# A change to a kernel

A Trainium2 kernel in raw Bass. Each change is traced through the code before it is run; then its result is given, and at the end why.

## The inputs

From the reference program:

~~~python
D_MODEL = 1024
BATCH = 1
SEQ = 256
DEPTH = 1
HEAD_DIM = 64
N_SWA_HEADS = 8
N_SWA_KV = 2
WINDOW = 128
BLOCK = 128
N_DSA_HEADS = 4
N_IDX_HEADS = 4
IDX_DIM = 64
TOPK_MAX = 256
N_MEM_HEADS = 4
MEM_LEN = 256
N_BRANCH = 3
D_FF = 4 * D_MODEL
ROPE_THETA = 10000.0
EPS = 1e-6
SWA_WIDTH = N_SWA_HEADS * HEAD_DIM
SWA_KV_WIDTH = N_SWA_KV * HEAD_DIM
DSA_WIDTH = N_DSA_HEADS * HEAD_DIM
MEM_WIDTH = N_MEM_HEADS * HEAD_DIM
IN_SPLITS = (SWA_WIDTH, SWA_KV_WIDTH, SWA_KV_WIDTH,
             DSA_WIDTH, HEAD_DIM, HEAD_DIM,
             N_IDX_HEADS * IDX_DIM, IDX_DIM, N_IDX_HEADS,
             MEM_WIDTH, N_BRANCH * D_MODEL)
D_IN = sum(IN_SPLITS)
DEPTH_2 = 2
N_A_LAYERS = DEPTH_2 // 2
N_B_LAYERS = DEPTH_2 - N_A_LAYERS
DN_ALPHA = (2.0 * DEPTH_2) ** 0.25
DN_BETA = (8.0 * DEPTH_2) ** -0.25
LN_EPS = 1e-5
FFN_DIM = int(math.ceil(8 * D_MODEL / 3 / 256)) * 256
SGU_HIDDEN = 4 * D_MODEL
SGU_HALF = SGU_HIDDEN // 2
SGU_GROUPS = 8
SGU_CHUNK = 128
N_HEADS = 16
def setup_inputs(seed=0):
    out = dict(first_inputs(seed))
    for name, value in second_inputs(seed + 1).items():
        if name != "x":
            out[name + "_2"] = value
    return out
def setup_inputs(seed=0):
    import zlib
    import numpy as np
    out = dict(_drawn_inputs(seed))
    spreads = {}
    factors = {'g_mix': 3.291,
     'b_gate': 8.0,
     'sinks': 23.624,
     'g_mem': 8.0,
     'g_mlp': 3.131,
     'g_final': 2.758,
     'rel_table_2': 4.062,
     'sgu_ln_g_2': 8.0,
     'sgu_ln_b_2': 51.02,
     'sgu_b_s_2': 4.737,
     'cmp_b1_2': 22.891}
    for name, (base, spread) in spreads.items():
        noise = np.random.default_rng([zlib.crc32(name.encode()), seed]).standard_normal(out[name].shape)
        drawn = base * np.exp(spread * noise) if base else spread * noise
        out[name] = jnp.asarray(drawn.astype(out[name].dtype))
    for name, factor in factors.items():
        out[name] = (out[name] * factor).astype(out[name].dtype)
    return out
~~~

## The kernel

This version passes the check below. Parts that the changes do not touch are left out, as marked.

~~~python
from contextlib import ExitStack
import numpy as np
import concourse.bass as bass
from concourse import mybir
F32 = mybir.dt.float32
I32 = mybir.dt.int32
BF16 = mybir.dt.bfloat16
F32R = mybir.dt.float32r
ACT = mybir.ActivationFunctionType
ALU = mybir.AluOpType
AX = mybir.AxisListType
P = 128
S = 256
NB = S // P
D = 1024
KT = D // P
HD = 64
UNIT = 2048
UC = UNIT // KT
# ... lines 20 to 29 left out
C_QS, C_KS, C_VS, C_QD, C_KD, C_VD, C_QI, C_KI, C_WI, C_QM, C_GATE = (
# ... lines 31 to 33 left out
LAST_WIDE = C_QM - 4 * UC
N_IDX = 4
TOPK = min(256, S // 4)
T_QS, T_KS, T_QD, T_KD, T_QI, T_KI, T_QM, N_QKT = 0, 4, 5, 7, 8, 10, 11, 13
N_TURN = T_QM
R_COLS = T_QM * P
MLP_CHUNKS = 4 * D // UC
FFN = 2816
FFN_CHUNKS = FFN // UC
# ... lines 43 to 68 left out
def plan_units():
    u = [("proj", i) for i in range(N_PROJ)] + [("memkv", i) for i in range(2)]
    u += [("gate", i) for i in range(12)]
# ... lines 72 to 80 left out
            out += [("w1", f, c), ("w3", f, c), ("w2", f, c - 1)]
        return out + [("w2", f, FFN_CHUNKS - 1)]
    u += ffn(0)
    u += [("sv", i) for i in range(8)] + [("su", i) for i in range(8)] + [("so", i) for i in range(8)]
    u += ffn(1)
    u += [("kv", i) for i in KV_ORDER]
    u += ffn(2)
    u += [("qg", 0)] + [("q", i) for i in range(4)] + [("wo", i) for i in range(4)]
# ... lines 89 to 94 stand in the diff
        ("G", 7, 1), ("V", 2), ("G", 8, 0), ("S", 3, 1), ("G", 8, 1), ("G", 9, 0), ("G", 9, 1), ("T", 3), ("G", 10, 0),
        ("V", 3), ("G", 10, 1), ("G", 11, 0), ("G", 11, 1)]
ACT1 = [("G", 1, 0), ("G", 1, 1), ("R", "gate", 4), ("G", 2, 0), ("E", 0), ("G", 2, 1), ("R", "gate", 5), ("G", 3, 0),
        ("T", 0), ("E", 1), ("G", 3, 1), ("R", "gate", 6), ("G", 4, 0), ("O", 0), ("G", 4, 1), ("T", 1), ("E", 2),
        ("R", "gate", 7), ("G", 5, 0), ("G", 5, 1), ("O", 1), ("R", "gate", 8), ("N", 2), ("G", 6, 0),
        ("G", 6, 1), ("T", 2), ("R", "gate", 9), ("G", 7, 0), ("G", 7, 1), ("O", 2), ("R", "gate", 10), ("G", 8, 0), ("E", 3),
        ("G", 8, 1), ("R", "gate", 11), ("G", 9, 0), ("G", 9, 1), ("T", 3), ("G", 10, 0), ("R", "pswa", 0), ("O", 3),
        ("G", 10, 1), ("R", "pswa", 1), ("G", 11, 0), ("G", 11, 1), ("R", "pdm", 0)]
def plan_tiles():
# ... lines 104 to 108 left out
    def shared_norm(n, tiles):
        return half_norm(n, 0) + [("n", n, 1, 0), tiles[0], ("n", n, 1, 1), tiles[1]]
# ... lines 111 to 117 left out
        out = []
        for s in steps:
            if s[0] == "G":
                out += [("g", 2 * s[1] + s[2])]
            elif s[0] == "T":
                out += [("T", s[1], p) for p in range(4)]
        return out
# ... lines 125 to 131 stand in the diff
    names += [("ma", 2, 0), ("hm", 0), ("hm", 1), ("rel",), ("ma", 2, 1)]
    names += [("ma", c, f) for c in range(3, MLP_CHUNKS) for f in range(2)]
    names += ffn(0)
    names += shared_norm(4, [("sv", 0, b) for b in range(NB)])
    names += [("sv", g, b) for g in range(1, 4) for b in range(NB)]
    names += [("su", i) for i in range(15)] + [("mix", i) for i in range(2)] + [("su", 15)]
    names += [("mix", i) for i in range(2, 16)]
# ... lines 139 to 154 left out
    held, out, turn = [0] * 8, {}, 0
    begun = {}
    for seq, name in enumerate(names):
        if name[0] == "n" and name[1] in (3, 4, 5, 6, 8) and name[2:] == (0, 0):
            f = {n: f for f, n in TOK.items()}.get(name[1])
            tiles = {4: ("sv", 0), 6: ("kv",)}.get(name[1], ("f", f, 0))
            for tile in (name, tiles + (0,), ("n", name[1], 0, 1), tiles + (1,)):
                begun[tile], turn = turn % 4, turn + 1
# ... lines 163 to 170 left out
        elif name[0] == "spread":
# ... lines 172 to 186 left out
        elif name in (("pt", N_PAIR - 2, 3), ("pt", N_PAIR - 1, 2)):
            bank, turn = (turn + 1) % 4, turn + 1
        elif name in (("ov", N_PAIR - 2), ("pt", N_PAIR - 1, 3)):
            bank, turn = (turn - 1) % 4, turn + 1
        else:
            bank, turn = turn % 4, turn + 1
# ... lines 193 to 209 left out
def plan_split_slots():
    slots, turn = [], 0
    for name in SPLIT_NAMES:
# ... lines 213 to 216 left out
        else:
            slots.append(turn % SPLIT)
            turn += 1
# ... lines 220 to 223 left out
def by_token(name):
    if name[0] in ("w1", "w3"):
        return name[1] in TOK and name[2] == 0
    return name[0] == "sv" or name[0] == "proj" and name[1] < WIDE_PROJ or name in (("mu", 0), ("mu", 1), ("kv", KV_ORDER[0]), ("kv", KV_ORDER[1]))
# ... lines 228 to 240 left out
def width(name):
    if name in (("proj", WIDE_PROJ - 2), ("proj", WIDE_PROJ - 1)):
        return 4 * LAST_WIDE
    return KT * (3 * NH if name == ("qg", 0) else UC)
# ... lines 245 to 272 left out
for _s in MIX1:
# ... lines 274 to 283 left out
def two_blocks(nc, t, out):
    ctx = ExitStack()
    with ctx:
# ... lines 287 to 306 left out
        gain_rows = sb("gain_rows", [P, 2, D])
        gain_bc, bias_bc = gain_rows[:, 0, :], gain_rows[:, 1, :]
# ... lines 309 to 316 left out
        with nc.sbuf_tensor("arena", [P, ARENA], F32) as arena:
# ... lines 318 to 333 left out
        mv = sb("mv", [P, NB, 2])
# ... lines 335 to 357 left out
        def take(at, *shape, of=None):
            n = int(np.prod(shape))
            a = (arena if of is None else of)[:, at[0]:at[0] + n]
# ... lines 361 to 367 left out
        prob_early = [a.rearrange("p (k s) -> p k s", k=8)
                      for a in (xn_flat, gain_rows[:].rearrange("p b d -> p (b d)"))]
        idx_tmp = xn_flat[:, 0:S]
        at = [0]
        mem_rows = gain_rows[:]
# ... lines 373 to 382 left out
        at = [2 * KT * S]
        rel_rows = take(at, NH)[0:33]
        onehot = take(at, N_REL)[0:33]
        rel_out = take(at, N_REL)
        rel_wide = take(at, P)[0:33]
        at = [2 * KT * S]
        proj = take(at, NB, C_GATE)
        qkT = take(at, N_QKT, S)
        rope_tmp = qkT[:].rearrange("p a s -> p (a s)")[:, 0:4 * NB * 10 * 32].rearrange(
            "p (x b h e) -> p x b h e", x=4, b=NB, h=10)
        memT = take([at[0]], KT, S)
        gate_rest = take(at, 6, S)
        kmT = take(at, 2, S)
        vm = take(at, NB, S)
        isc = take(at, NB, S)
        maskD = take(at, NB, S)
        def gate_tile(i):
            return gate_rest[:, i, :] if i < 6 else shared_rows[:, (i - 6) * S:(i - 5) * S]
        both_hT = (hT_hi, hT_lo)
        both_two = (two[:, 0], two[:, 1])
# ... lines 403 to 446 left out
        tile_done = sem("tile_done")
# ... lines 448 to 461 left out
        angle_ready, trig_ready = sem("angle_ready"), sem("trig_ready")
        roped_ready = sem("roped_ready")
# ... lines 464 to 488 left out
        dve_step, act_step, pool_step = sem("dve_step"), sem("act_step"), sem("pool_step")
# ... lines 490 to 494 left out
        def tile_copied(eng, name):
            eng.wait_ge(tile_read[TILES[name][0]], TILES[name][1] + 1)
# ... lines 497 to 518 left out
            def link(ins):
                ins.then_inc(step, 1)
                count[0] += 1
                eng.wait_ge(step, count[0])
# ... lines 523 to 525 left out
        def attention(n):
            tiles = []
            if n < 2:
                for h in range(8):
# ... lines 530 to 532 left out
                    tiles.append((qkT[part, T_QS + j, n * P:(n + 1) * P], qkT[part, T_KS, 0:w], w,
                                  mask_swa[:, S - w:S], 0.125, sinks[:, h:h + 1],
                                  [proj[:, k, C_VS + kv * HD:C_VS + (kv + 1) * HD] for k in range(n + 1)],
                                  64 * (h % 2), (h // 2) * P))
            else:
                for b in range(NB):
                    for h in (0, 2, 1, 3):
                        part = slice(64 * (h % 2), 64 * (h % 2) + 64)
                        qs = slice(b * P, (b + 1) * P)
                        o = (64 * (h % 2), (h // 2) * S + b * P)
                        if n == 2:
                            tiles.append((qkT[part, T_QM + h // 2, qs], kmT[part, h // 2, :], S, zeros[:, :], 0.125,
                                          GONE, [vm[:, k, h * HD:(h + 1) * HD] for k in range(NB)], *o))
                        else:
                            w = P * (b + 1)
                            tiles.append((qkT[part, T_QD + h // 2, qs], qkT[part, T_KD, 0:w], w, maskD[:, b, 0:w],
                                          0.125, GONE,
                                          [proj[:, k, C_VD:C_VD + HD] for k in range(b + 1)], *o))
            return tiles
# ... lines 552 to 572 left out
        def _(sp):
            def up(w, c0, n=UC):
                return w.rearrange("(k p) c -> p k c", p=P)[:, :, c0:c0 + n]
            def wide(w, c0, half, n=2 * UC):
# ... lines 577 to 585 left out
            def source(name):
                kind, i = name[0], name[-1]
                return {
                    "proj": lambda: wide(w_in, i // 2 * 2 * UC, i % 2, width(name) // 4) if i < WIDE_PROJ else up(w_in, C_QM),
                    "memkv": lambda: up(t["w_mem_kv"][0], i * UC),
                    "gate": lambda: up(w_in, C_GATE + i * UC),
                    "pswa": lambda: t["w_proj_swa"][0].rearrange("(k p) c -> p k c", p=P)[:, :, i * 512:(i + 1) * 512],
                    "wout": lambda: down(t["w_out"][0], i),
                    "mu": lambda: up(t["w_mlp_in"][0], i * UC) if i > 1 else wide(t["w_mlp_in"][0], 0, i),
                    "md": lambda: down(t["w_mlp_out"][0], i),
                    "w1": lambda: w1[name[1]][:, :, i * UC:(i + 1) * UC],
                    "w3": lambda: w3[name[1]][:, :, i * UC:(i + 1) * UC],
                    "w2": lambda: w2[name[1]][i],
                    "sv": lambda: wide(t["sgu_w_in_2"][0], SGU + i // 2 * 2 * UC, i % 2),
                    "su": lambda: up(t["sgu_w_in_2"][0], i * UC),
                    "so": lambda: down(t["sgu_w_out_2"][0], i),
                    "kv": lambda: up(t["kv_w_2"], i * UC),
                    "qg": lambda: up(t["nsa_w_qg_2"][0], D, 48),
                    "q": lambda: up(t["nsa_w_qg_2"][0], i * UC),
                    "wo": lambda: down(t["nsa_w_o_2"][0], i),
                }[kind]()
            def wide_pair(name):
                if name[0] == "kv":
                    return [(t["kv_w_2"], i * UC) for i in KV_ORDER[0:2]], KV_ORDER.index(name[1])
                f = name[1]
                return [(t[w][f // 2, f % 2], 0) for w in ("ffn_w1_2", "ffn_w3_2")], ("w1", "w3").index(name[0])
            def load(name):
# ... lines 613 to 621 left out
                if from_two_places(name):
                    pair, half = wide_pair(name)
                    for j, (w, c0) in enumerate(pair):
                        sp.dma_start(ring[:, u % SLOTS, :].rearrange("p (k c) -> p k c", k=4)[:, :, j * UC:(j + 1) * UC],
                                     wide(w, c0, half, UC)).then_inc(arrived[u % SLOTS], 16)
# ... lines 627 to 634 left out
            def load_loop(first, turns, sources, between=None):
                u, q = UNITS[first], SPLITS[first]
                load(first)
                if between:
                    between()
# ... lines 640 to 649 left out
            def column(w, c):
                return lambda i: w[:, :, bass.ds(sp.snap(i * (c[0] * UC) + c[1] * UC), UC)]
# ... lines 652 to 673 left out
            def load_piece(j):
                u, k0, k1 = PIECES[j]
                dst = ring[:, u, k0 * 2 * UC:k1 * 2 * UC].rearrange("p (k c) -> p k c", k=k1 - k0)
                sp.dma_start(dst, source(("proj", u))[:, k0:k1, :]).then_inc(arrived[u] if k1 == 4 else piece_in[j], 16)
# ... lines 678 to 687 left out
            load(("proj", 3))
# ... lines 689 to 691 left out
            for i in range(4, N_PROJ):
                load(("proj", i))
            sp.dma_start(memT, t["memT"]).then_inc(memT_in, 16)
            sp.dma_start(mem_rows, t["mem"][0].rearrange("(b p) d -> p b d", p=P)).then_inc(mem_in, 16)
            some("memkv", 2)
            some("gate", 12)
# ... lines 698 to 733 left out
        def _(pe):
# ... lines 735 to 753 left out
            def turn(o, a, n=P):
# ... lines 755 to 843 left out
            def first_units(n, units, tiles):
# ... lines 845 to 848 left out
                def lows_made(b, h):
                    tile_copied(pe, ("n", n, b, h))
                o = {}
                have(units[0])
                o[0] = open_tile(tiles[0])
# ... lines 854 to 867 left out
                o[1] = open_tile(tiles[1])
# ... lines 869 to 881 left out
            def turn_rows(n, b, h):
# ... lines 883 to 888 left out
                for k in range(4):
                    ins = turn(o[:, k * P:(k + 1) * P], rows[:, b, (h * 4 + k) * P:(h * 4 + k + 1) * P])
# ... lines 891 to 913 left out
            def some(u, b, w, a, ks=range(4), stop=False):
                return wide_products(o[b], ("proj", u), u % 2, b, w, a, ks, stop)
            def piece(j):
# ... lines 917 to 929 left out
                    some(u, b, 0, 1, ks)
                if last:
                    have(("proj", u))
                else:
                    pe.wait_ge(piece_lo, piece_at(j))
                for b in range(NB):
                    ins = some(u, b, 1, 0, ks, stop=u == 1)
# ... lines 937 to 947 stand in the diff
                    if u % 2:
                        ins.then_inc(tile_done, 1)
                owed[0] += 1
            def spread(i):
                pe.wait_ge(diag_ready, i + 1)
                place = open_tile(("spread", i))
                for b in range(NB):
                    ins = mm(place[:, b * P:(b + 1) * P], ones[:, :], diag[:, i, b, :], True, True)
                    settle(ins)
                ins.then_inc(tile_done, 1)
            pe.wait_ge(ones_made, 1)
            for j, (u, _, k1) in enumerate(PIECES):
# ... lines 960 to 967 stand in the diff
            have(("proj", WIDE_PROJ))
            for f in range(2):
                place = open_tile(("qm", f))
                up_T_split(place[:, 0:S], parts(("proj", WIDE_PROJ), KT), f * P, P).then_inc(tile_done, 1)
            owed[0] += 1
            pe.wait_ge(mem_lo, KT)
            have(("memkv", 0))
            for f in range(2):
                o = open_tile(("mk", f))
                up_T_split(o[:, 0:S], parts(("memkv", 0), KT), f * P, P, both_two).then_inc(tile_done, 1)
            owed[0] += 1
            spread(1)
            have(("memkv", 1))
            for b in range(NB):
                o = open_tile(("mv", b))
                up_tok_split(o[:, 0:S], parts(("memkv", 1), KT), S, b, both_two).then_inc(tile_done, 1)
            owed[0] += 1
            def gate(i, f):
                have(("gate", i))
                o = open_tile(("g", 2 * i + f))
                up_T_split(o[:, 0:S], parts(("gate", i), KT), f * P, P).then_inc(tile_done, 1)
# ... lines 989 to 1007 stand in the diff
                    pe.wait_ge(score_read[n % 3], n // 3)
                return score_banks[n % 3]
            def index_scores(half):
                tiles = [open_pair(("I", 2 * half + a)) for a in range(2)]
                for b in range(NB):
                    w = P * (b + 1)
                    for a in range(2):
                        part = slice(64 * a, 64 * a + 64)
                        ins = mm(tiles[a][:, b * S:b * S + w], qkT[part, T_QI + half, b * P:(b + 1) * P],
                                 qkT[part, T_KI, 0:w], True, True)
                        if b:
                            ins.then_inc(score_done, 1)
                        else:
                            settle(ins)
            def score_pairs(n, half):
                tiles = attention(n)
                pairs = both(n, half)
                o = [open_pair((n, p)) for p in pairs]
                for a in range(2):
                    for p, bank in zip(pairs, o):
                        q, k, w = tiles[2 * p + a][:3]
# ... lines 1029 to 1033 left out
            def turn_probs(n, p):
                tiles = attention(n)
# ... lines 1036 to 1040 left out
                for a in range(2):
                    for k in range(tiles[2 * p + a][2] // P):
                        ins = turn(o[:, (a * 2 + k) * P:(a * 2 + k + 1) * P],
# ... lines 1044 to 1046 left out
            def values(n, pairs):
                tiles = attention(n)
                if pairs[0] == 0 and n:
                    pe.wait_ge(o_read, n)
                for p in pairs:
                    tile_copied(pe, ("T", n, p))
                if len(pairs) == 1:
                    order = [(pairs[0], a, k) for k in range(n + 1) for a in range(2)]
                else:
                    order = [(p, a, k) for a in range(2) for k in range(tiles[2 * pairs[0]][2] // P) for p in pairs]
                for p, a, k in order:
                    _, _, w, _, _, _, v, part, col = tiles[2 * p + a]
# ... lines 1059 to 1065 left out
            def batch(step):
                what, n = step
                if what == "T":
                    for p in range(4):
                        turn_probs(n, p)
                elif n < 2:
                    for p in range(4):
                        values(n, (p,))
# ... lines 1074 to 1080 stand in the diff
                    score_pairs(*s[1:])
                elif s[0] == "G":
                    gate(*s[1:])
                else:
                    batch(s)
            pe.wait_ge(o_read, 4)
            for j in range(KT // 2):
                have(("pswa", j // 2))
# ... lines 1089 to 1104 left out
            def split_in_turn(first, k, i, tiles):
                q = SPLITS[first] + k
                pe.wait_ge(split_ready, i * BODY + (AHEAD + q + 1))
                return [r.rearrange("p (k c) -> p k c", k=tiles) for r in halves(q + BODY, UNIT)]
            def mlp(n):
                def turn_hidden(c):
                    for b in range(NB):
                        tile_copied(pe, ("m", b))
                    o = open_tile(("hm", c))
                    for ft in range(2):
                        for b in range(NB):
                            ins = turn(o[:, ft * S + b * P:ft * S + (b + 1) * P],
# ... lines 1117 to 1154 left out
                tile_copied(pe, ("rel",))
# ... lines 1156 to 1169 left out
            def ffn(f, between=None):
# ... lines 1171 to 1180 left out
                def first_by_features():
                    have(("w1", f, 0))
                    tiles = []
                    for ft in range(2):
                        tiles.append(open_tile(("f", f, 0, ft)))
                        up_T_split(tiles[ft][:, 0:S], parts(("w1", f, 0), KT), ft * P, P)
                    owed[0] += 1
                    between(0)
                    have(("w3", f, 0))
                    for ft in range(2):
                        up_T_split(tiles[ft][:, S:2 * S], parts(("w3", f, 0), KT), ft * P, P).then_inc(tile_done, 1)
                    owed[0] += 1
                    between(1)
                def turn_hidden():
                    for b in range(NB):
                        tile_copied(pe, ("f", f, 0, b))
                    o = open_tile(("ht", f))
                    for ft in range(2):
                        for b in range(NB):
                            ins = turn(o[:, ft * S + b * P:ft * S + (b + 1) * P], hid_tok[:, b, ft * P:(ft + 1) * P])
# ... lines 1201 to 1207 left out
                def chunk(c):
# ... lines 1209 to 1212 left out
                    elif c == 0:
                        between(2)
                    have(("w3", f, c + 1))
                    up_unit("a3", c + 1, parts(("w3", f, c + 1), KT))
                    if c == 0 and f not in TOK:
                        for m in range(2):
                            tile_copied(pe, ("ch", 1, m))
# ... lines 1220 to 1286 left out
            for s in KV_ORDER[2:]:
                have(("kv", s))
                tiles = [open_tile(("kT", s, f)) for f in range(2)]
                for f in range(2):
                    up_T_split(tiles[f][:, 0:S], parts(("kv", s), KT), f * P, P).then_inc(tile_done, 1)
# ... lines 1292 to 1304 left out
            def turn_compressed(s):
                tile_copied(pe, ("cr", s))
# ... lines 1307 to 1320 left out
            for m in range(2):
                tile_copied(pe, ("ch", 0, m))
# ... lines 1323 to 1329 left out
            for m in range(2):
                tile_copied(pe, ("ch", 1, m))
# ... lines 1332 to 1366 left out
            for b in range(NB):
                tile_copied(pe, ("n", 7, b, 0))
# ... lines 1369 to 1374 left out
            for b in range(NB):
                tile_copied(pe, ("n", 7, b, 1))
# ... lines 1377 to 1384 left out
            def gate_rows():
                tile_copied(pe, ("qg",))
                o = open_tile(("qt",))
                for b in range(NB):
                    ins = turn(o[:, b * 3 * NH:(b + 1) * 3 * NH], nsa_gT[:, b * P:(b + 1) * P], 3 * NH)
                    settle(ins)
                ins.then_inc(tile_done, 1)
            def pair_scores(i, b):
                if b == 0:
                    tile_copied(pe, ("q", i))
# ... lines 1395 to 1406 left out
            def compressed_scores(c):
                for i in range(4 * c, 4 * c + 4):
                    tile_copied(pe, ("q", i))
# ... lines 1410 to 1416 left out
            def compressed_probs(c):
                o = open_tile(("ct", c))
                pe.wait_ge(pc_ready, c + 1)
                for g in range(2):
                    for b in range(NB):
                        ins = turn(o[:, (g * NB + b) * P:(g * NB + b + 1) * P],
# ... lines 1423 to 1425 left out
            def pair_probs(i):
                for p in range(4):
                    o = open_tile(("pt", i, p))
                    pe.wait_ge(probs_ready, 4 * i + p + 1)
                    for br in range(2):
                        for k in range(p // 2 + 1):
                            ins = turn(o[:, (br * 2 + k) * P:(br * 2 + k + 1) * P],
# ... lines 1433 to 1435 left out
            def pair_values(i):
                tile_copied(pe, ("ct", i // 4))
                for p in range(4):
                    tile_copied(pe, ("pt", i, p))
                o = open_tile(("ov", i))
                g = i // 2
                heads = [o[64 * hh:64 * hh + 64, 0:S] for hh in range(2)]
                for hh in range(2):
                    r = (2 * i + hh) % 4
                    settle(mm(heads[hh], vc[:, g, r * HD:(r + 1) * HD], pcT[:, g, :], True, False))
                for br in range(2):
                    for hh in range(2):
                        mm(heads[hh][:, P:S], vv[:, br * NB + 1, g, :], probT[:, 2 + hh, br, 1, :], False, False)
                for br in range(2):
                    for hh in range(2):
                        ins = mm(heads[hh], vv[:, br * NB, g, :], probT[:, hh:4:2, br, 0, :], False, br == 1)
# ... lines 1452 to 1458 left out
            for name in (("kT", 2, 1), ("kT", 4, 1), ("kv", 1), ("ck",), ("cv",)):
                tile_copied(pe, name)
# ... lines 1461 to 1493 left out
            tile_copied(pe, ("ov", N_PAIR - 4))
# ... lines 1495 to 1506 left out
        def _(act):
            link = chained(act, act_step)
            act.dma_start(colv[:], t["cols"]).then_inc(cols_in, 16)
            act.dma_start(ring[:, 0, 0:2 * UC], t["w_in"][0][0:P, 0:2 * UC]).then_inc(piece_in[0], 16)
            def round_unit(name, i=None, offset=0):
                u, q = UNITS[name] + offset, SPLITS[name] + offset
                n = width(name)
                free = split_free(name) if i is None else i * BODY + (u - SPLIT + 1)
                act.wait_ge(arrived[u % SLOTS], (0 if i is None else i * (16 * BODY // SLOTS)) + arrival(u))
                if i is not None or free:
                    act.wait_ge(unit_used, free)
                if name == ("wout", 3):
                    act.wait_ge(unit_used, UNITS[("pdm", 1)] + 1)
                elif name == ("so", 7):
                    act.wait_ge(hid_ready, MLP_CHUNKS + FFN_CHUNKS + 8)
                act.activation(halves(q if i is None else q + BODY, n)[0], ring[:, u % SLOTS, 0:n],
                               ACT.Copy).then_inc(hi_ready, 1)
            def round_next(name, k):
                round_unit(ORDER[UNITS[name] + k])
            def deviation(n, b):
                act.wait_ge(var_ready, NB * n + b + 1)
                src = msq[:, b:b + 1] if n < 4 else mv[:, b, 1:2]
# ... lines 1529 to 1537 left out
            def scale_second_half(n):
# ... lines 1539 to 1543 left out
                link(act.activation(minus_mean[:], mv[:, 0, 0:1], ACT.Copy, scale=-1.0))
# ... lines 1545 to 1547 left out
            def shared_norm(n, between, following, then=None):
# ... lines 1549 to 1552 left out
                round_unit(between)
# ... lines 1554 to 1571 left out
            def round_piece(j):
                u, k0, k1 = PIECES[j]
                hi, _ = halves(u, UNIT)
                cols = slice(k0 * 2 * UC, k1 * 2 * UC)
                act.wait_ge(arrived[u] if k1 == 4 else piece_in[j], 16)
                act.activation(hi[:, cols], ring[:, u, cols], ACT.Copy).then_inc(hi_ready if k1 == 4 else piece_hi, 1)
            def copy_proj(g, b):
                n = width(("proj", 2 * g)) // 4
                act.wait_ge(diag_ready, 1)
                copy_streams(("p", g, b), proj[:, b, g * 2 * UC:g * 2 * UC + n], n, rstd[:, b:b + 1])
            def rows_deviation(n, b):
                act.wait_ge(mem_in if n else x_in[b], 16)
                act.activation(squares, (mem_rows if n else resid)[:, b, :], ACT.Square, scale=1.0 / 32.0,
                               accum_out=msq[:, b:b + 1]).then_inc(var_ready, 1)
                deviation(n, b)
            act.wait_ge(cols_in, 16)
            for j, (u, k0, k1) in enumerate(PIECES):
                if u < 2:
                    for k in range(4 * u + k0, 4 * u + k1):
                        if k in COLUMN_STARTS:
                            act.wait_ge(xT_in[COLUMN_STARTS.index(k)], 16)
                        round_columns(hT_hi, xT, k, V_GX, x_hi)
                round_piece(j)
            round_unit(("proj", 3))
# ... lines 1596 to 1610 stand in the diff
            ahead = ORDER[UNITS[("memkv", 0)]:]
            round_unit(ahead.pop(0))
            for b in range(NB):
                rows_deviation(1, b)
            for b in range(NB):
                copy_proj(2, b)
            round_unit(ahead.pop(0))
            act.wait_ge(h_scaled, 1)
            act.wait_ge(unit_used, UNITS[("proj", WIDE_PROJ)] + 1)
# ... lines 1620 to 1624 left out
            for b in range(NB):
                copy_streams(("mv", b), vm[:, b, :], S, rstd_mem[:, b:b + 1])
            round_unit(("gate", 2))
            def gate(i, f):
                f += 2 * i
                o = tile_ready(act, ("g", f))
                row = (f % 8) * N_VEC + V_BG + f // 8
                act.activation(in_order(gate_tile(f)), from_streams(o[:, 0:S]), ACT.Tanh, scale=0.5,
# ... lines 1633 to 1642 stand in the diff
                act.wait_ge(neg_ready, n + 1)
                if n < 2:
                    act.activation(sink_exp[:, m], sink_in[:, m], ACT.Exp)
                for k, tile in enumerate(attention(n)):
                    if (n, k) == (3, 4):
                        act.wait_ge(neg_ready, n + 2)
                    s = probs_of(n)[:, k, 0:tile[2]]
# ... lines 1650 to 1659 left out
            def copy_probs(n):
                tiles = attention(n)
                for p in range(4):
# ... lines 1663 to 1665 left out
                    w = tiles[2 * p][2]
# ... lines 1667 to 1674 left out
            for s in ACT1:
                if s[0] == "G":
                    gate(*s[1:])
# ... lines 1678 to 1727 left out
            def ffn(f, following, between=None):
                first = ("w1", f, 1)
                def silu(c, ft):
# ... lines 1731 to 1738 left out
                    else:
                        tile_copied(act, ("a1", f, c, ft))
# ... lines 1741 to 1758 left out
                else:
                    round_unit(first)
                    between(0)
                    silu(0, 0)
                    silu(0, 1)
                    between(1)
                    round_next(first, 1)
                    round_next(first, 2)
                    between(2)
# ... lines 1768 to 1793 left out
            def gelu_v(g, b):
                o = tile_ready(act, ("sv", g, b))
                act.activation(in_order(vtok[:, b, g * 2 * UC:(g + 1) * 2 * UC]), from_streams(o[:, :]),
# ... lines 1797 to 1806 left out
            for i in range(8):
# ... lines 1808 to 1811 left out
                if i == 1:
                    for b in range(NB):
                        act.wait_ge(sgu_var, b + 1)
                        act.activation(sd[:, b:b + 1], mv[:, b, 1:2], ACT.Sqrt, bias=eps[:, 1:2]).then_inc(sgu_sd, 1)
# ... lines 1816 to 1831 left out
            for s in KV_ORDER[2:]:
                for f in range(2):
                    copy_streams(("kT", s, f), keys(key_slot[s], 0)[:, f, :])
                tile_copied(act, ("kT", s, 1))
# ... lines 1836 to 1973 left out
            act.activation(minus_mean[:], mv[:, 1, 0:1], ACT.Copy, scale=-1.0).then_inc(mean_negated, 1)
# ... lines 1975 to 1982 left out
        def _(dve):
# ... lines 1984 to 2005 left out
            def low_unit(name, i=None, offset=0):
                u, q = UNITS[name] + offset, SPLITS[name] + offset
                dve.wait_ge(hi_ready, (0 if i is None else i * BODY) + (q + 1))
                if i is None and SPLIT_NAMES[q - 1] in BY_POOL:
                    dve.wait_ge(split_ready, AHEAD + q)
                n = width(name)
                hi, lo = halves(q if i is None else q + BODY, n)
                dve.tensor_tensor(lo, ring[:, u % SLOTS, 0:n], hi.bitcast(F32), ALU.subtract).then_inc(split_ready, 1)
            def low_next(name, k):
                low_unit(ORDER[UNITS[name] + k])
            def begin_low(name):
                u, q = UNITS[name], SPLITS[name]
                dve.wait_ge(hi_ready, q + 1)
                n = BEGUN_BY_DVE[name] * UC
# ... lines 2020 to 2024 left out
            def low_piece(j):
# ... lines 2026 to 2030 left out
                hi, lo = (r[:, k0 * 2 * UC:k1 * 2 * UC] for r in halves(u, UNIT))
                dve.tensor_tensor(lo, ring[:, u, k0 * 2 * UC:k1 * 2 * UC], hi.bitcast(F32), ALU.subtract
# ... lines 2033 to 2040 left out
            def factor_ready(i):
                o = tile_ready(dve, ("spread", i))
                link(dve.tensor_copy(factor[:, i, :], o[:, 0:S]))
                dve.sem_inc(frees(("spread", i)), 1)
            def by_spread(i, dst, name):
                o = tile_ready(dve, name)
                dve.tensor_tensor(in_order(dst), from_streams(o[:, 0:S]), in_order(factor[:, i, :]),
                                  ALU.mult).then_inc(frees(name), 1)
# ... lines 2049 to 2061 left out
            def statistics(n, b):
                ins = dve.bn_aggr(mv[:, b, :], stats[:, b, 0:2, :])
                if n < 4:
                    link(ins)
                    ins = dve.scalar_tensor_tensor(out=msq[:, b:b + 1], in0=mv[:, b, 0:1], scalar=mv[:, b, 0:1],
                                                   in1=mv[:, b, 1:2], op0=ALU.mult, op1=ALU.add)
# ... lines 2068 to 2070 left out
            def make_rows(n, b, h):
# ... lines 2072 to 2076 left out
                else:
                    if h == 0:
                        dve.wait_ge(var_ready, NB * n + b + 1)
                    link(dve.scalar_tensor_tensor(out=d, in0=r, scalar=mv[:, b, 0:1], in1=gain_bc[:, cols],
# ... lines 2081 to 2102 left out
            def shared_norm(n, between):
# ... lines 2104 to 2115 left out
                if n == 2:
                    low_unit(between)
                low_turned(n, 1, 1)
                if n != 2:
                    low_unit(between)
            dve.memset(ones[:], 1.0).then_inc(ones_made, 1)
            dve.wait_ge(cols_in, 16)
            half_bias = colv[:, 0:KT * N_VEC]
            dve.tensor_scalar(half_bias, half_bias, 0.5, None, ALU.mult).then_inc(cols_ready, 1)
            for j, (u, k0, k1) in enumerate(PIECES):
                if u < 2:
                    for k in range(4 * u + k0, 4 * u + k1):
                        dve.wait_ge(x_hi, k + 1)
                        low_columns(hT_hi, hT_lo, xT, k, V_GX, x_lo)
# ... lines 2130 to 2138 stand in the diff
                ins = dve.scalar_tensor_tensor(out=xT[:, k, :], in0=xT[:, k, :], scalar=colv[:, V_GX + k:V_GX + k + 1],
# ... lines 2140 to 2145 stand in the diff
                sin, cos = (trig[:, i].unsqueeze(2).to_broadcast([P, NB, nh, 32]) for i in range(2))
                tmp = [rope_tmp[:, i, :, 0:nh, :] for i in range(4)]
                dve.tensor_tensor(tmp[0], x1, cos, ALU.mult)
                dve.tensor_tensor(tmp[1], x2, sin, ALU.mult)
                dve.tensor_tensor(tmp[2], x2, cos, ALU.mult)
                link(dve.tensor_tensor(tmp[3], x1, sin, ALU.mult))
                for half, (a, b, op) in enumerate(((0, 1, ALU.subtract), (2, 3, ALU.add))):
                    for h0, n, dst in places:
                        ins = dve.tensor_tensor(dst[:, :, :, half * 32:half * 32 + 32], tmp[a][:, :, h0:h0 + n, :],
                                                tmp[b][:, :, h0:h0 + n, :], op)
                return ins
# ... lines 2157 to 2188 stand in the diff
                    n = PAIRS[("I", h)]
                    dve.wait_ge(score_done, n + 1)
                    o = score_banks[n % 3]
                    for b in range(NB):
                        w = P * (b + 1)
                        s = isc[:, b, 0:w]
                        ins = dve.tensor_scalar(idx_tmp[:, 0:w] if h else s, o[:, b * S:b * S + w], 0.0,
# ... lines 2196 to 2214 left out
            def maxima(n, half):
                m = prob_place(n)
                if half == 0 and prob_held(n) is not None:
                    dve.wait_ge(tile_done, TILES[("T", prob_held(n), 3)][2] + 1)
                tiles = attention(n)
                for p in both(n, half):
# ... lines 2221 to 2223 left out
                    for a in range(2):
                        k = 2 * p + a
                        _, _, w, addend, scale, first = tiles[k][:6]
# ... lines 2227 to 2255 left out
                        ins.then_inc(prob_ready, 1)
            def low_out(n):
                dve.wait_ge(o_rounded, n + 1)
                hi, src = out_place(n, 0)
                lo, _ = out_place(n, 1)
                dve.tensor_tensor(lo, src, hi.bitcast(F32), ALU.subtract).then_inc(o_read, 1)
            dve.wait_ge(fills, 1)
# ... lines 2263 to 2269 stand in the diff
            maxima(0, 1)
            low_unit(("gate", 3))
            maxima(1, 0)
            normalize(0)
            low_unit(("gate", 4))
            maxima(1, 1)
            low_unit(("gate", 5))
# ... lines 2277 to 2280 left out
            low_unit(("gate", 6))
            select(0)
            normalize(2)
            low_unit(("gate", 7))
            low_out(1)
            low_unit(("gate", 8))
            select(1)
            maxima(3, 0)
            low_unit(("gate", 9))
            maxima(3, 1)
            low_unit(("gate", 10))
            low_out(2)
            normalize(3)
            low_unit(("gate", 11))
# ... lines 2295 to 2305 left out
            tile_copied(dve, ("g", 7))
# ... lines 2307 to 2312 left out
            tile_copied(dve, ("g", 23))
# ... lines 2314 to 2336 left out
            def mlp():
                first = ("mu", 1)
                def hidden(c, i=None):
                    t0, t2, t6 = (0, 0, 0) if i is None else (i * MLP_BODY, i * 2, i * BODY)
                    x = c % MLP_BODY
                    for f in range(2):
                        b, held, seq = TILES[("ma", c if i is None else MLP_BODY + c, f)]
                        if i is not None:
# ... lines 2345 to 2353 left out
                def last_hidden():
# ... lines 2355 to 2357 left out
                    for f in range(2):
# ... lines 2359 to 2362 left out
                        tile_copied(dve, name)
# ... lines 2364 to 2374 left out
                def low_hidden(c):
# ... lines 2376 to 2380 left out
                    tile_copied(dve, ("hm", c))
# ... lines 2382 to 2411 left out
            def ffn(f, following):
# ... lines 2413 to 2422 left out
                def low_hidden():
# ... lines 2424 to 2428 left out
                    tile_copied(dve, ("ht", f))
                    dve.sem_inc(hid_ready, 1)
                def add_tile(kind, c, ft, i=None):
                    b, held, seq = TILES[(kind, f, c if i is None else FFN_BODY + c, ft)]
                    t2, t8 = (0, 0) if i is None else (i * 2, i * 4 * FFN_BODY)
                    if i is not None:
# ... lines 2435 to 2455 left out
                def hidden(c, ft, i=None):
                    t4, t6 = (0, 0) if i is None else (i * 2 * FFN_BODY, i * BODY)
# ... lines 2458 to 2468 left out
                def first_hidden(ft):
# ... lines 2470 to 2477 left out
                    tile_copied(dve, ("f", f, 0, ft))
# ... lines 2479 to 2536 left out
            def v_stats(b):
                tile_copied(dve, ("sv", 3, b))
# ... lines 2539 to 2541 left out
                dve.bn_aggr(mv[:, b, :], stats[:, b, :, :]).then_inc(sgu_var, 1)
# ... lines 2543 to 2548 left out
            for b in range(NB):
                dve.wait_ge(sgu_sd, b + 1)
                link(dve.reciprocal(rstd[:, b:b + 1], sd[:, b:b + 1]))
                link(dve.tensor_scalar(vtok[:, b, :], vtok[:, b, :], mv[:, b, 0:1], rstd[:, b:b + 1],
# ... lines 2553 to 2560 left out
            def gated(i):
                if i >= MLP_BODY:
                    dve.wait_ge(unit_used, UNITS[("so", i - MLP_BODY)] + 1)
                for ft in (2 * i, 2 * i + 1):
                    tile_copied(dve, ("su", ft))
# ... lines 2566 to 2570 left out
                    tile_copied(dve, ("mix", ft))
# ... lines 2572 to 2593 left out
            for s in range(2):
                tile_copied(dve, ("kT", s, 1))
# ... lines 2596 to 2623 left out
            def pair_maxima(i, b):
                m = i % PROBS
                if b == 0 and pair_held(i) is not None:
# ... lines 2627 to 2636 left out
            def compressed_maxima(c):
# ... lines 2638 to 2645 left out
                tile_copied(dve, ("cs", c))
# ... lines 2647 to 2675 left out
            def low_attended(i):
# ... lines 2677 to 2680 left out
                tile_copied(dve, ("ov", i))
# ... lines 2682 to 2695 left out
            tile_copied(dve, ("qt",))
# ... lines 2697 to 2733 left out
            dve.bn_aggr(mv[:, 0, :], stats[:, 0, 0:2, :]).then_inc(var_ready, 1)
# ... lines 2735 to 2737 left out
            dve.scalar_tensor_tensor(out=last_shift[:, 0:1], in0=mv[:, 0, 0:1], scalar=-1.0, in1=rstd[:, 0:1],
                                     op0=ALU.mult, op1=ALU.mult).then_inc(last_scale, 1)
            def centre(b, h):
                cols = slice(h * 512, (h + 1) * 512)
                link(dve.scalar_tensor_tensor(out=resid[:, b, cols], in0=resid[:, b, cols], scalar=mv[:, b, 0:1],
# ... lines 2743 to 2753 left out
            dve.bn_aggr(mv[:, 1, :], stats[:, 1, 0:2, :]).then_inc(var_ready, 1)
# ... lines 2755 to 2763 left out
        def _(pool):
            link = chained(pool, pool_step)
            def rest_of_low(name):
                q, u = SPLITS[name], UNITS[name]
                n = BEGUN_BY_DVE[name] * UC
# ... lines 2769 to 2818 left out
            tile_copied(pool, ("rel",))
# ... lines 2820 to 2926 left out
~~~

## The check

Each version is built for the chip and then run in the instruction-level simulator with its race detector on. The run must end, and the outputs must be finite and agree with the reference within bounds. A version can fail by a data race, a semaphore race, a deadlock, NaN or inf, wrong values, a read of memory that it has not written, or a refusal by the build. The simulator fills memory that was never written with NaN and refuses most reads of bytes that still belong to an earlier tile.

## Change 1, to the kernel above

~~~diff
--- before.py
+++ after.py
@@ -89,6 +89,7 @@
     u += ffn(3)
     return u
 N_PAIR = NH // 2
+TURN_FIRST, TURN_LAST = (4, 5, 3), (0, 1, 2)
 MIX1 = [("I", 0), ("G", 1, 0), ("I", 1), ("G", 1, 1), ("S", 0, 0), ("G", 2, 0), ("S", 0, 1), ("G", 2, 1), ("S", 1, 0),
         ("G", 3, 0), ("S", 1, 1), ("T", 0), ("G", 3, 1), ("G", 4, 0), ("V", 0), ("S", 2, 0), ("G", 4, 1), ("S", 2, 1),
         ("T", 1), ("G", 5, 0), ("G", 5, 1), ("V", 1), ("S", 3, 0), ("G", 6, 0), ("G", 6, 1), ("T", 2), ("G", 7, 0),
@@ -125,7 +126,7 @@
     names += [("p", 0, b) for b in range(NB)] + [("spread", 0)] + [("p", 1, b) for b in range(NB)]
     names += [("p", 2, b) for b in range(NB)] + [("qm", f) for f in range(2)]
     names += [("mk", f) for f in range(2)] + [("spread", 1)] + [("mv", b) for b in range(NB)]
-    names += [("g", 0)] + [("turn", i) for i in range(-(-N_TURN // 2))] + [("g", 1)]
+    names += [("g", 0), ("g", 1)] + [("turn", i) for i in TURN_FIRST + TURN_LAST]
     names += mix(MIX1)
     names += [("mw", j) for j in range(KT // 2)] + [("mg", ft) for ft in range(KT)]
     names += shared_norm(2, [("m", 0), ("m", 1)])
@@ -937,11 +938,13 @@
                     if u == 1 and last:
                         ins.then_inc(tile_done, 1)
                 owed[0] += last
-            def whole(u):
+            def whole(u, between=None):
                 pe.wait_ge(hi_ready, u + 1)
                 for b in range(NB):
                     some(u, b, 0, 0)
                     some(u, b, 0, 1)
+                if between is not None:
+                    between()
                 have(("proj", u))
                 for b in range(NB):
                     ins = some(u, b, 1, 0, stop=u % 2 == 1)
@@ -960,8 +963,7 @@
                 if u == 2 and k1 < 4:
                     o = [open_tile(("p", 1, b)) for b in range(NB)]
                 piece(j)
-            spread(0)
-            whole(3)
+            whole(3, lambda: spread(0))
             o = [open_tile(("p", 2, b)) for b in range(NB)]
             whole(4)
             whole(5)
@@ -989,19 +991,17 @@
                 owed[0] += f
             pe.wait_ge(h_lo, 1)
             gate(0, 0)
-            pe.wait_ge(roped_ready, 1)
-            for i in range(-(-N_TURN // 2)):
+            gate(0, 1)
+            def turn_roped(tiles):
+                for i in tiles:
+                    turn_pair_of_tiles(i)
+            def turn_pair_of_tiles(i):
                 o = open_tile(("turn", i))
                 for j in range(2 * i, min(2 * i + 2, N_TURN)):
                     for b in range(NB):
                         ins = turn(o[:, ((j % 2) * NB + b) * P:((j % 2) * NB + b + 1) * P], roped[:, b, j * P:(j + 1) * P])
                         settle(ins)
                 ins.then_inc(tile_done, 1)
-            gate(0, 1)
-            for i in range(-(-N_TURN // 2)):
-                tile_copied(pe, ("turn", i))
-            for name in ("qm", "mk", "mv"):
-                tile_copied(pe, (name, 1))
             def open_pair(key):
                 n = PAIRS[key]
                 if n >= 3:
@@ -1074,7 +1074,19 @@
                 else:
                     for half in range(2):
                         values(n, both(n, half))
-            for s in MIX1:
+            pe.wait_ge(roped_ready, 1)
+            turn_roped(TURN_FIRST)
+            for i in TURN_FIRST[0:2]:
+                tile_copied(pe, ("turn", i))
+            index_scores(0)
+            pe.wait_ge(roped_ready, 2)
+            turn_roped(TURN_LAST)
+            for s in MIX1[1:]:
+                if s[0] == "S" and s[1:] == (0, 0):
+                    for i in TURN_FIRST[2:] + TURN_LAST:
+                        tile_copied(pe, ("turn", i))
+                    for name in ("qm", "mk", "mv"):
+                        tile_copied(pe, (name, 1))
                 if s[0] == "I":
                     index_scores(s[1])
                 elif s[0] == "S":
@@ -1596,15 +1608,15 @@
             act.wait_ge(angle_ready, 1)
             act.activation(trig[:], ang[:, 2:4], ACT.Sin).then_inc(trig_ready, 1)
             load_table(ACT.Sqrt)
-            for b in range(NB):
-                rows_deviation(0, b)
+            rows_deviation(0, 0)
             round_unit(("proj", 4))
+            rows_deviation(0, 1)
             for b in range(NB):
                 copy_proj(0, b)
             round_unit(("proj", 5))
+            round_unit(("proj", 6))
             for b in range(NB):
                 copy_proj(1, b)
-            round_unit(("proj", 6))
             act.wait_ge(memT_in, 16)
             for k in range(KT):
                 round_columns(two[:, 0], memT, k, V_GM, mem_hi)
@@ -1633,10 +1645,10 @@
                                bias=colv[:, row:row + 1]).then_inc(frees(("g", f)), 1)
             act.wait_ge(cols_ready, 1)
             gate(0, 0)
-            for i in range(-(-N_TURN // 2)):
+            gate(0, 1)
+            for i in TURN_FIRST + TURN_LAST:
                 n = min(2, N_TURN - 2 * i)
                 copy_tile(("turn", i), qkT[:, 2 * i:2 * i + n, :].rearrange("p a s -> p (a s)"), n * S)
-            gate(0, 1)
             round_unit(("gate", 3))
             def exps(n):
                 m = prob_place(n)
@@ -2130,9 +2142,9 @@
                 low_piece(j)
             angles()
             low_unit(("proj", 3))
+            low_unit(("proj", 4))
             dve.wait_ge(ident_made, 1)
             rows_factor(0)
-            low_unit(("proj", 4))
             factor_ready(0)
             dve.wait_ge(x_lo, KT)
             for k in range(KT):
@@ -2140,6 +2152,7 @@
                                                in1=factor[:, 0, :], op0=ALU.mult, op1=ALU.mult)
             ins.then_inc(h_scaled, 1)
             low_unit(("proj", 5))
+            low_unit(("proj", 6))
             def rope(c0, nh, places):
                 v = proj[:, :, c0:c0 + nh * HD].rearrange("p b (h e) -> p b h e", e=HD)
                 x1, x2 = v[:, :, :, 0:32], v[:, :, :, 32:64]
@@ -2157,32 +2170,34 @@
             def heads(tile, n):
                 return roped[:, :, tile * P:tile * P + n * HD].rearrange("p b (h e) -> p b h e", e=HD)
             qs = roped[:, :, 0:4 * P].rearrange("p b (j v e) -> p b j v e", j=4, v=2)
-            dve.wait_ge(trig_ready, 1)
-            for b in range(NB):
-                tile_copied(dve, ("p", (C_VS - 1) // (2 * UC), b))
-            link(rope(C_QS, 10, [(0, 4, qs[:, :, :, 0, :]), (4, 4, qs[:, :, :, 1, :]), (8, 2, heads(T_KS, 2))]))
-            low_unit(("proj", 6))
             for k in range(KT):
                 dve.wait_ge(mem_hi, k + 1)
                 low_columns(two[:, 0], two[:, 1], memT, k, V_GM, mem_lo)
             low_unit(("memkv", 0))
             rows_factor(1)
-            low_unit(("memkv", 1))
+            for f in range(2):
+                by_spread(0, qkT[:, T_QM + f, :], ("qm", f))
+            dve.wait_ge(trig_ready, 1)
             for b in range(NB):
                 tile_copied(dve, ("p", (C_VD - 1) // (2 * UC), b))
             kd = heads(T_KD, 2)
             link(rope(C_QD, 5, [(0, 4, heads(T_QD, 4)), (4, 1, kd[:, :, 0:1]), (4, 1, kd[:, :, 1:2])]))
+            low_unit(("memkv", 1))
+            factor_ready(1)
             for f in range(2):
-                by_spread(0, qkT[:, T_QM + f, :], ("qm", f))
+                by_spread(1, kmT[:, f, :], ("mk", f))
             dve.wait_ge(h_hi, 1)
             dve.tensor_tensor(hT_lo.rearrange("p k s -> p (k s)"), xn_flat, hT_hi.rearrange("p k s -> p (k s)").bitcast(F32),
                               ALU.subtract).then_inc(h_lo, 1)
             low_unit(("gate", 0))
             ki = heads(T_KI, 2)
             rope(C_QI, 5, [(0, 4, heads(T_QI, 4)), (4, 1, ki[:, :, 0:1]), (4, 1, ki[:, :, 1:2])]).then_inc(roped_ready, 1)
-            factor_ready(1)
-            for f in range(2):
-                by_spread(1, kmT[:, f, :], ("mk", f))
+            low_unit(("gate", 1))
+            dve.wait_ge(roped_ready, 1)
+            for b in range(NB):
+                tile_copied(dve, ("p", (C_VS - 1) // (2 * UC), b))
+            rope(C_QS, 10, [(0, 4, qs[:, :, :, 0, :]), (4, 4, qs[:, :, :, 1, :]), (8, 2, heads(T_KS, 2))]).then_inc(roped_ready, 1)
+            dve.wait_ge(roped_ready, 2)
             link(dve.tensor_scalar(wsc[:], proj[:, :, C_WI:C_WI + N_IDX], N_IDX ** -0.5 * HD ** -0.5, None, ALU.mult))
             def index():
                 for h in range(N_IDX):
@@ -2263,7 +2278,6 @@
             dve.wait_ge(sink_ld, 16)
             dve.wait_ge(const_in, 16)
             dve.wait_ge(unit_used, UNITS[("memkv", 1)] + 1)
-            low_unit(("gate", 1))
             low_unit(("gate", 2))
             index()
             maxima(0, 0)
~~~

### Trace

1. The hunks, in order.
 - `TURN_FIRST, TURN_LAST = (4, 5, 3), (0, 1, 2)` is added.
 - `plan_tiles` puts `("g", 1)` before the turns and orders the turns 4,5,3,0,1,2. This touches PSUM banks and tile counts.
 - PE `whole` gains `between`; `spread(0)` now sits inside `whole(3)`.
 - PE runs `gate(0, 1)` before the turns, and the turn loop becomes a function.
 - PE waits `roped_ready` 1, turns 4,5,3, runs `index_scores(0)`, waits `roped_ready` 2, then turns 0,1,2. The waits for the remaining copies move to just before `("S", 0, 0)`.
 - ACT interleaves `rows_deviation(0, 1)` with unit 4 and rounds unit 6 before `copy_proj(1, b)`.
 - ACT runs `gate(0, 1)` first, then copies the turns in the new order into `qkT`.
 - DVE runs `low_unit` 4 before `rows_factor(0)`, and unit 6 early.
 - DVE now ropes in the order QD, QI (increment), QS (increment). The kmT, qm and `memkv` work moves around them.
 - DVE's `low_unit(("gate", 1))` moves up to just before the QS rope.

2. Tile plan against PE order. The plan has `g 0, g 1, turn 4, 5, 3, 0, 1, 2`, then the mix. PE opens gate(0,0), gate(0,1), turns 4,5,3, index pair 0, turns 0,1,2, then `MIX1[1:]`. ACT reads g0, g1, then 4,5,3,0,1,2. Index pairs use `score_banks`, apart from the `turn % 4` banks, and `("I", 0)` is still the first pair. The orders agree on all three engines for the rotating banks.

3. Does `spread(0)` inside `whole(3)` break an accumulation? It is planned as its own tile between p0 and p1, while unit 3 accumulates into the p1 tiles. Previously it ran between units 2 and 3, with those tiles also open. It now runs between matmuls that have no stop, but its first write goes to a different tile. The bank lines for `spread` are left out. Within the printed plan it closes.

4. Could the early split work deadlock? DVE's `low_unit(("proj", 4))` needs `hi_ready` 5. ACT rounds unit 4 after `rows_deviation(0, 0)`. That call's `deviation` waits only for `var_ready`, which ACT's own Square increments. DVE then makes `rows_factor(0)`, which gives `diag_ready` 1, and `copy_proj(0, b)` proceeds. ACT rounds unit 4 before `copy_proj(0, b)` in both versions, so its slot wait gains no new dependency on that copy. Unit 6 is rounded before `copy_proj(1, b)`; `split_free` is left out, but the printed p2 tiles follow p1 in the rotation and need no p1 copy. No cycle is visible.

5. The mem chain on DVE. `by_spread(0, ..., ("qm", f))` needs proj 6, whose low part now comes earlier. `factor_ready(1)` needs PE's `spread(1)`, which follows the mk tiles; those need `memkv` 0, already lowered. kmT shares columns with `memT`: `memT` is taken at `[at[0]]` with 8*256 = 2048 columns, and gate_rest 1536 + kmT 512 fill the same 2048. DVE's `low_columns` reads of `memT` come after `mem_hi`, hence after ACT's reads, and before the kmT writes. The mk matmuls need `mem_lo` to reach KT, and `by_spread(1, ...)` waits for the mk tile. That closes it.

6. Are the sources of the three ropes present? QD and QI wait for the copies of p group `(C_VD - 1) // 512`. QS waits for group `(C_VS - 1) // 512`; C_VS = 512 + 128 = 640, so group 1, columns through 1023. These waits cover the reads. PE's first turns read `roped` columns of tiles 8,9 / 10 / 6,7. T_QD..T_KD is 5..7 and T_QI..T_KI is 8..10, so after `roped_ready` 1 tiles 6 to 10 hold finished values. Tile 5 is in turn 2, a last turn. The split of turns matches `roped`.

7. Where do the rope's temporaries live? `rope_tmp = qkT[:].rearrange("p a s -> p (a s)")[:, 0:4 * NB * 10 * 32]`: 4*2*10*32 = 2560 fp32 columns of `qkT`, 256 per tile, hence qkT tiles 0 to 9. Plane x covers 640 columns: plane 0 is 0-639, plane 1 is 640-1279, plane 2 is 1280-1919, plane 3 is 1920-2559. The QS rope has nh = 10, so it writes all of every plane.

8. Who else writes those columns then? DVE increments `roped_ready` to 1 with the QI rope, lowers gate 1, waits `roped_ready` 1, waits for the p group 1 copies, and starts QS: `dve.tensor_tensor(tmp[0], x1, cos, ALU.mult)` through `tmp[3]`. PE passes `pe.wait_ge(roped_ready, 1)` and turns 4, 5, 3. ACT runs `copy_tile(("turn", i), qkT[:, 2 * i:2 * i + n, :]...)`. For i = 4, n = 2: tiles 8 and 9, columns 2048-2559, inside plane 3. For i = 5: tile 10, columns 2560-2815, outside. For i = 3: tiles 6 and 7, columns 1536-2047, inside planes 2 and 3.

9. Does anything order the two? ACT's copy follows PE's `tile_done`, which follows `roped_ready` 1. DVE's QS rope also follows only `roped_ready` 1 and old p copies, plus `hi_ready` for gate 1, which ACT's remaining rounding gives without waiting for the turn copies: in ACT's printed order `round_unit(("gate", 2))` already precedes `gate(0, 0)`. ACT waits for no second `roped_ready`. DVE waits for no turn copy before QS. In the removed order all three ropes preceded the single `roped_ready` increment, and that kept the scratch and the copies apart. Two engines now write qkT columns 2048-2559 with no edge, and DVE also reads its temporaries from there.

10. Is there a reader too? `index_scores(0)` multiplies `qkT[part, T_QI + 0, ...]`, tile 8, with `T_KI`, tile 10, after the copies of turns 4 and 5 only. DVE's `tmp[3]` may write tile 8 before, during or after that read. The Trainium skill's architecture page states that the engines run in parallel and synchronise only through semaphores, and that unsynced access to the same memory is a hazard. If the rope lands after the copy, QI data is replaced by products of the swa queries and tile 9 is spoiled too. Tiles 0 to 5 are safe, since turns 0,1,2 come after `roped_ready` 2.

11. Later places. `wsc` is computed after `roped_ready` 2 and is linked. `index()` follows `low_unit(("gate", 2))` as before. The remaining waits before `("S", 0, 0)` cover turns 3,0,1,2, qm, mk and mv before attention reads them. Index half 1 reads tiles 9 and 10, whose turn copies were already waited for.

12. Ranking. The missing edge between the QS rope's scratch and ACT's copies of turns 4 and 3 exists on every schedule, so the race detector should meet it first. Wrong values would only be the consequence. The forecast is a data race in SBUF on qkT tiles 6 to 9.

Verdict before the run: it fails with a data race (chance of passing: 4 in 100).

### Result

The version failed with a data race.

~~~text
RaceCondition: Single-core race (core 0)
WRITE(arena) without proper synchronization with prior op WRITE(arena) which is DVE instruction #92, but this WRITE is only synchronized with DVE instructions through #87.
Prior Instruction I-9575 : DVE TensorTensor out=[dt.float32@arena_set+9480:[[14496, 128], [1, 640]]] in=[dt.float32@arena_set+4096:[[14496, 128], [1732, 2], [64, 10], [1, 32]], dt.float32@trig_set:[[128, 128], [32, 2], [0, 10], [1, 32]]] op=AluOpType.mult  update:S[dve_step]++1
Current Instruction I-7993 : ACT Activation wait:S[tile_done]>=17 out=[dt.float32@arena_set+9608:[[14496, 128], [1, 512]]] in=[dt.float32@bank0_set:[[512, 128], [1, 512]], 0, 1, 0] func=ActivationFunctionType.Copy  update:S[tile_read0]++1
~~~

## Trying a fix

Steps 7 to 9 found this fault. DVE #92 writes `tmp[3]` of the QS rope at arena 9480-10119, plane 3; ACT's copy of turn 4 writes 9608-10119, `qkT` tiles 8 and 9, knowing DVE only through #87. The scratch must stay inside tiles 0 to 5, copied after `roped_ready` 2.

~~~diff
--- before.py
+++ after.py
@@ -390,6 +390,6 @@
         proj = take(at, NB, C_GATE)
         qkT = take(at, N_QKT, S)
-        rope_tmp = qkT[:].rearrange("p a s -> p (a s)")[:, 0:4 * NB * 10 * 32].rearrange(
-            "p (x b h e) -> p x b h e", x=4, b=NB, h=10)
+        rope_tmp = qkT[:].rearrange("p a s -> p (a s)")[:, 0:4 * NB * 6 * 32].rearrange(
+            "p (x b h e) -> p x b h e", x=4, b=NB, h=6)
         memT = take([at[0]], KT, S)
         gate_rest = take(at, 6, S)
@@ -2197,5 +2197,6 @@
             for b in range(NB):
                 tile_copied(dve, ("p", (C_VS - 1) // (2 * UC), b))
-            rope(C_QS, 10, [(0, 4, qs[:, :, :, 0, :]), (4, 4, qs[:, :, :, 1, :]), (8, 2, heads(T_KS, 2))]).then_inc(roped_ready, 1)
+            link(rope(C_QS, 4, [(0, 4, qs[:, :, :, 0, :])]))
+            rope(C_QS + 4 * HD, 6, [(0, 4, qs[:, :, :, 1, :]), (4, 2, heads(T_KS, 2))]).then_inc(roped_ready, 1)
             dve.wait_ge(roped_ready, 2)
             link(dve.tensor_scalar(wsc[:], proj[:, :, C_WI:C_WI + N_IDX], N_IDX ** -0.5 * HD ** -0.5, None, ALU.mult))
~~~

Six heads take 4*2*6*32 = 1536 columns, exactly tiles 0 to 5, which ACT fills only from turns made after `roped_ready` 2. The early copies of tiles 6 to 10 then meet no scratch. QS runs as 4 and 6 heads, with a link before the scratch is reused; one increment still ends it, so counts hold. Remaining risks are another use of `rope_tmp`, the place of `roped`, or a bank clash in left-out lines that this race hid. Chance of passing: 77 in 100.

The patched version passed the check.

The run confirms that scratch inside `qkT` tiles 0 to 5 removes the race and that no second fault was behind it; the patched version was not run on a chip. It cures the fault and keeps the early turns. It gives up the single QS pass: 14 tensor instructions in place of 10, and two more links, the one between the two ropes and the one inside the second. An ACT wait for `roped_ready` 2 before its first turn copy would also order the pair, but would hold back `index_scores(0)`.

## Why change 1 failed

Two writes of the same bytes by different engines need an ordering edge, and a shared predecessor is not one: this rule comes from the message. Before the change, one `roped_ready` increment after all three ropes protected the scratch.

A chip would be exposed too: the Trainium skill's architecture page, "Trainium Architecture — The Big Picture", calls unsynced concurrent access to the same memory a real hazard. Not run there.

The trace in hindsight. The forecast was right, by the right cause. Steps 7 to 9 decided it.

Step 10 is false in "products of the swa queries": tile 8 is offset 128-383 of plane 3, which holds heads 4 to 9 of block 0 and heads 0 and 1 of block 1, and heads 8 and 9 are keys. Its read hazard at tile 8 stands, not run.

Step 6's cover for QD (columns 768-1023, group 1) needs ACT's copy order too, since the named wait is for group 2. The same holds for QS columns 0-511, which are group 0, while its named wait is for group 1. Step 3's "between matmuls that have no stop" holds for the matmuls next to `spread(0)`; in `whole(3)` the calls after `between()` do pass `stop=u % 2 == 1`, which is true. Its point that the p1 accumulation is still open there, while `spread(0)` writes a tile of its own, is not changed by that. Steps 3 and 4 leaned on the left-out bank and `split_free` lines; the patched version keeps those orders and passed, which settles them for the simulator only.

To carry over. When one readiness increment is split so that consumers start before a later producer step, check where that later step keeps its scratch, in columns, against what the early consumers write and read.
